# A change to a kernel

A Trainium2 kernel in Tile. Each change is traced through the code before it is run; then its result is given, and at the end why.

## The inputs

From the reference program:

~~~python
D_MODEL = 1024
BATCH = 1
SEQ = 512
DEPTH = 1
MIX_WIDTH = 512
FOX_HEAD_DIM = 64
FOX_HEADS = MIX_WIDTH // FOX_HEAD_DIM
FOX_BLOCK = 128
HGRN_KEY_DIM = 64
HGRN_HEADS = MIX_WIDTH // HGRN_KEY_DIM
HGRN_VAL_DIM = MIX_WIDTH // HGRN_HEADS
HGRN_CHUNK = 64
RWKV_HEAD_DIM = 64
RWKV_HEADS = MIX_WIDTH // RWKV_HEAD_DIM
RWKV_DECAY_RANK = 64
RWKV_ICLR_RANK = 64
RWKV_VRES_RANK = 32
RWKV_GATE_RANK = 128
RWKV_LN_EPS = 64e-5
N_BRANCH = 3
D_FF = 2816
CONV_WIDTH = 3
NORM_EPS = 1e-6
MASK_VALUE = -1e30
LOG_FLOOR = 1e-30
FOX_SIZES = (MIX_WIDTH, MIX_WIDTH, MIX_WIDTH, FOX_HEADS)
HGRN_SIZES = (MIX_WIDTH, MIX_WIDTH, MIX_WIDTH, MIX_WIDTH)
RWKV_SIZES = (MIX_WIDTH, MIX_WIDTH, MIX_WIDTH, RWKV_DECAY_RANK, RWKV_ICLR_RANK, RWKV_GATE_RANK)
GATE_SIZES = (D_MODEL, D_MODEL, D_MODEL)
GROUP_SIZES = (sum(FOX_SIZES), sum(HGRN_SIZES), sum(RWKV_SIZES), sum(GATE_SIZES))
N_IN = sum(GROUP_SIZES)
kernel_name = 'hybrid_fox_hgrn2_rwkv7_block'
_first_inputs = setup_inputs
~~~

The reference program's inputs, by name, type and shape:

~~~text
x: float32 [1, 512, 1024]
c: float32 [1, 1024]
w_ada: float32 [1, 1024, 6144]
b_ada: float32 [1, 6144]
norm1_g: float32 [1, 1024]
norm2_g: float32 [1, 1024]
w_in: float32 [1, 1024, 8456]
fox_b_f: float32 [1, 8]
fox_q_gain: float32 [1, 64]
fox_k_gain: float32 [1, 64]
hgrn_lb: float32 [1, 512]
hgrn_o_gain: float32 [1, 64]
rwkv_mu: float32 [1, 1792]
rwkv_w0: float32 [1, 512]
rwkv_w2: float32 [1, 64, 512]
rwkv_a0: float32 [1, 512]
rwkv_a2: float32 [1, 64, 512]
rwkv_g2: float32 [1, 128, 512]
rwkv_k_k: float32 [1, 512]
rwkv_k_a: float32 [1, 512]
rwkv_r_k: float32 [1, 8, 64]
rwkv_ln_w: float32 [1, 512]
rwkv_ln_b: float32 [1, 512]
rwkv_vres_down: float32 [0, 1024, 32]
rwkv_vres_mu: float32 [0, 32]
rwkv_v0: float32 [0, 512]
rwkv_v2: float32 [0, 32, 512]
w_branch: float32 [1, 3, 512, 1024]
w_out: float32 [1, 1024, 1024]
w_up: float32 [1, 1024, 5632]
conv_w: float32 [1, 3, 5632]
conv_b: float32 [1, 5632]
w_down: float32 [1, 2816, 1024]
~~~

## The kernel

This version passes the check below. Parts that the changes do not touch are left out, as marked.

~~~python
import math
from contextlib import ExitStack
import concourse.bass as bass
import concourse.tile as tile
from concourse import mybir
from concourse._compat import with_exitstack
F32 = mybir.dt.float32
F32R = mybir.dt.float32r
I32 = mybir.dt.int32
AF = mybir.ActivationFunctionType
ALU = mybir.AluOpType
AX = mybir.AxisListType
PSUM = bass.MemoryType.PSUM
DRAM = bass.MemoryType.DRAM
D, S, W, DFF = 1024, 512, 512, 2816
FOX0, HG0, RW0, GA0 = 0, 1544, 3592, 5384
EXPM = math.exp(-0.5)
CONST_COLS = [("ident", 128), ("gmask0", 128), ("gmask1", 128), ("bones", 128),
              ("hind32", 32), ("half16", 2), ("half32", 2), ("id64", 64), ("sel8", 8), ("i16", 256), ("causal", 512)]
CONST_OFF, _o = {}, 0
for _n, _w in CONST_COLS:
    CONST_OFF[_n] = (_o, _o + _w)
    _o += _w
NCONST = _o
LEVELS = (1, 2, 4, 8, 16, 32)
ROWS = [("b_ada", 48), ("norm1_g", 8), ("norm2_g", 8), ("rwkv_mu", 14), ("rwkv_w0", 4), ("rwkv_a0", 4),
        ("rwkv_k_k", 4), ("rwkv_k_a", 4), ("rwkv_r_k", 4), ("rwkv_ln_w", 4), ("rwkv_ln_b", 4),
        ("hgrn_lb", 4), ("fox_q_gain", 1), ("fox_k_gain", 1), ("hgrn_o_gain", 1), ("fox_b_f", 1)]
ROW_OFF, _o = {}, 0
for _n, _w in ROWS:
    ROW_OFF[_n] = _o
    _o += _w
NROWS = _o
NFIRST = 56
@with_exitstack
def block_kernel(ctx: ExitStack, tc: tile.TileContext, I, out, dbg=None, upto=99):
    nc = tc.nc
    sync, v, s, g, pe = nc.sync, nc.vector, nc.scalar, nc.gpsimd, nc.tensor
    P = 128
    cp = ctx.enter_context(tc.tile_pool(name="c", bufs=1))
    hp = ctx.enter_context(tc.tile_pool(name="h", bufs=1))
    wp = ctx.enter_context(tc.tile_pool(name="w", bufs=3))
    bp = ctx.enter_context(tc.tile_pool(name="b", bufs=1))
    dp = ctx.enter_context(tc.tile_pool(name="d", bufs=1, space=DRAM))
    psm = ctx.enter_context(tc.tile_pool(name="psm", bufs=3, space=PSUM))
    psb = ctx.enter_context(tc.tile_pool(name="psb", bufs=5, space=PSUM))
    NP2 = 62
    WB = (3, 6, 6)
    LO_POOL = 3
    ADAB = 4
    ET = mybir.EngineType
    MAN = None
    LAT = (0.5, 2.5)
    MORDER = (1, 0, 2)
    cnt = [0]
    def nm(n):
        cnt[0] += 1
        return f"{n}_{cnt[0]}"
    def T2(n, shape=(P, 512), dt=F32):
        return bp.tile(list(shape), dt, tag="p2", bufs=NP2, name=nm(n))
    def small(n, shape, bufs=2):
        return bp.tile(list(shape), F32, tag="sm_" + n, bufs=bufs, name=nm(n))
    clk = [0.0]
    def mm(o, lhsT, rhs, start=True, stop=True):
        n = rhs.free_size() if hasattr(rhs, "free_size") else math.prod(rhs.shape[1:])
        if rhs.dtype == F32R:
            clk[0] += n / 2400
        else:
            half = (0.5 if lhsT.shape[0] <= 64 else 1.0) * (0.25 if math.prod(lhsT.shape[1:]) <= 32 else 1.0)
            clk[0] += half * max(0.17, n / 600)
        return pe.matmul(o, lhsT=lhsT, rhs=rhs, start=start, stop=stop)
    def transpose(o, i, idn):
        clk[0] += 0.11 if i.shape[0] > 64 else 0.07
        pe.transpose(o, i, idn)
    avail = {}
    def need(*keys):
        for k in keys:
            while k not in avail:
                yield None
        t = max(avail[k][0] for k in keys) - clk[0]
        if t > 0:
            yield t
        return [avail[k][1] for k in keys]
    def post(key, val, lat=0.0):
        avail[key] = (clk[0] + lat, val)
    def run(streams):
        live = [[gen, 0.0, False] for gen in streams]
        while live:
            done = False
            for st in live:
                if st[1] > clk[0] + 1e-9:
                    continue
                c0, n0 = clk[0], len(avail)
                try:
                    lat = next(st[0])
                except StopIteration:
                    live.remove(st)
                    done = True
                    break
                if lat is None and c0 == clk[0] and n0 == len(avail):
                    continue
                lat = lat or 0.0
                st[1] = clk[0] + (lat * LAT[0] + LAT[1] if lat else 0.0)
                done = True
                break
            if not done:
                later = [st[1] for st in live if st[1] > clk[0] + 1e-9]
                assert later, "streams wait for each other"
                clk[0] = min(later)
    def PSM():
        return psm.tile([P, 512], F32, tag="mm", name=nm("mm"))
    def PSB():
        return psb.tile([P, 512], F32, tag="br", name=nm("br"))
    def dump(name, ap_sb, ap_dram):
        if dbg is not None and name in dbg:
            sync.dma_start(ap_dram(dbg[name]), ap_sb)
    def bc(ap, axis, shape):
        return ap.unsqueeze(axis).broadcast_to(list(shape))
    def as3(t, b):
        return t.rearrange("p (a b) -> p a b", b=b)
    ET = mybir.EngineType
    if MAN:
        ctx.enter_context(tc.manual_schedule(engines=MAN))
    con = cp.tile([P, NCONST], F32, name="con")
    lmask = cp.tile([P, 6, 64], I32, name="lmask")
    last = {}
    def behind(key, emit):
        if key in last:
            with tc.issue_after(last[key]):
                r = emit()
        else:
            r = emit()
        last[key] = r.ins
        return r
    def first_dma(o, i):
        behind("dma", lambda: sync.dma_start(o, i))
    crow = cp.tile([8, P], F32, name="crow")
    first_dma(crow, I["c"].rearrange("l (a b) -> (l a) b", b=P))
    first_dma(con[:, 0:P], I["consts"][:, 0:P])
    def K(n):
        a, b = CONST_OFF[n]
        return con[:, a:b]
    ident = K("ident")
    neghalf = cp.tile([P, 64], F32, name="neghalf")
    g.memset(neghalf, -0.5)
    ones = cp.tile([P, P], F32, name="ones")
    g.memset(ones, 1.0)
    cols = cp.tile([P, NROWS], F32, name="cols")
    def C(n, j=0, k=1):
        o = ROW_OFF[n] + j
        return cols[:, o:o + k]
    def load_rows(names, first):
        q = first_dma if first else g.dma_start
        rows = T2("rows", [P, P])
        if not first:
            g.memset(rows, 0.0)
        base = 0 if first else NFIRST
        for n, w in names:
            o = ROW_OFF[n] - base
            src = I[n]
            if n == "fox_b_f":
                q(rows[o:o + 1, 0:8], src)
            elif w == 1:
                for hh in range(2):
                    q(rows[o:o + 1, hh * 64:hh * 64 + 64], src)
            else:
                src = src.rearrange("l (a b) -> (l a) b", b=128) if n != "rwkv_r_k" else src.rearrange(
                    "l (a e) d -> (l a) (e d)", e=2)
                q(rows[o:o + w, :], src)
        return rows
    def put_rows(rows, first):
        a, b = (0, NFIRST) if first else (NFIRST, NROWS)
        ps = PSB()
        pe.transpose(ps[:, 0:b - a], rows[0:b - a, :], ident[0:b - a, 0:b - a])
        v.tensor_copy(cols[:, a:b], ps[:, 0:b - a])
    modc = cp.tile([P, 48], F32, name="modc")
    def ada_load(j, start=False):
        raws = []
        for k in range(8):
            raw = T2("ada") if start else wp.tile([P, 512], F32, tag="ada", bufs=ADAB, name=nm("ada"))
            (first_dma if start else sync.dma_start)(raw, I["w_ada"][0, k * P:(k + 1) * P, j * 512:(j + 1) * 512])
            raws.append(raw)
        return raws
    rows1 = load_rows(ROWS[2:], False)
    ada_raw = {2: ada_load(2, True)}
    rows0 = load_rows(ROWS[:2], True)
    ada_raw[0] = ada_load(0, True)
    xt = [[T2("x") for _ in range(2)] for _ in range(4)]
    for tt in range(4):
        for hf in range(2):
            first_dma(xt[tt][hf], I["x"][0, tt * P:(tt + 1) * P, hf * 512:(hf + 1) * 512])
    ada_raw[3] = ada_load(3, True)
    w_in = I["w_in"][0]
    first_tiles = [RW0 + 12 * P, RW0 + 4 * P, RW0]
    fraw = []
    for c0 in first_tiles:
        raw = wp.tile([P, 4, P], F32, tag="raw", bufs=WB[0], name=nm("raw"))
        first_dma(raw, w_in[0:512, c0:c0 + P].rearrange("(k p) n -> p k n", p=P))
        fraw.append(raw)
    ada_raw[1] = ada_load(1, True)
    for i, c0 in enumerate(first_tiles):
        raw = wp.tile([P, 4, P], F32, tag="raw", bufs=WB[0], name=nm("raw"))
        first_dma(raw, w_in[512:1024, c0:c0 + P].rearrange("(k p) n -> p k n", p=P))
        fraw.append(raw)
    first_dma(con[:, P:], I["consts"][:, P:])
    first_dma(lmask, I["masks"].rearrange("p (a b) -> p a b", b=64))
    ps0 = PSB()
    pe.transpose(ps0[:, 0:8], crow, ident[0:8, 0:8])
    ccol = small("ccol", [P, 8], 1)
    v.tensor_copy(ccol, ps0[:, 0:8])
    cs = small("cs", [P, 8], 1)
    s.activation(cs, ccol, AF.Sigmoid)
    v.tensor_tensor(out=cs, in0=cs, in1=ccol, op=ALU.mult)
    cb = cp.tile([P, 8, 32], F32, name="cb")
    v.tensor_copy(cb, bc(cs, 2, [P, 8, 32]))
    sel = cp.tile([P, 1], F32, name="sel")
    v.tensor_reduce(out=sel, in_=ident.rearrange("p (a b) -> p a b", b=32)[:, :, 0], axis=AX.X, op=ALU.add)
    def ada_put(j, ps):
        v.tensor_tensor(out=modc[:, 4 * j:4 * j + 4], in0=ps[:, 0:4], in1=C("b_ada", 4 * j, 4), op=ALU.add)
    def ada_first(j):
        ps = PSM()
        for k in range(8):
            q = k % 4
            mm(ps[32 * q:32 * q + 32, :], cb[:, k, :], ada_raw[j][k], k < 4, k >= 4)
        part = T2("adap")
        s.activation(part, ps, AF.Copy)
        ps = PSM()
        for q in range(4):
            last["ada"] = mm(ps[:, q:q + 1], part[:, q * P:(q + 1) * P], sel).ins
        ada_put(j, ps)
    def rstd_of(ss, n, eps, dst, w):
        g.tensor_scalar(out=dst, in0=ss, scalar1=1.0 / n, scalar2=eps, op0=ALU.mult, op1=ALU.add)
        g.tensor_tensor(out=dst, in0=dst, in1=neghalf[:, :w], op=ALU.pow)
    hhi = hp.tile([P, 8, 512], F32R, tag="hhi", name="hhi")
    hlo = hp.tile([P, 8, 512], F32R, tag="hlo", name="hlo")
    def normed(xs):
        ss = small("ss", [P, 2], 4)
        for hf in range(2):
            junk = T2("junk")
            last["sq"] = s.activation(junk, xs[hf], AF.Square, accum_out=ss[:, hf:hf + 1]).ins
        v.tensor_tensor(out=ss[:, 0:1], in0=ss[:, 0:1], in1=ss[:, 1:2], op=ALU.add)
        r = small("r", [P, 1], 4)
        rstd_of(ss[:, 0:1], D, 1e-6, r, 1)
        pair = []
        for hf in range(2):
            t = T2("xn")
            last["xn"] = v.tensor_scalar_mul(t, xs[hf], r).ins
            pair.append(t)
        return pair
    def modulation(sc, gname, sc_j, ks):
        v.scalar_tensor_tensor(out=sc[:, ks], in0=modc[:, sc_j + ks.start:sc_j + ks.stop], scalar=1.0,
                               in1=C(gname, ks.start, ks.stop - ks.start), op0=ALU.add, op1=ALU.mult)
    def turned(xn, tts, k):
        ps = PSB()
        for i, tt in enumerate(tts):
            pe.transpose(ps[:, i * P:(i + 1) * P], xn[tt][k // 4][:, (k % 4) * P:(k % 4 + 1) * P], ident)
        return ps
    def modulated(ps, tts, k, sc, sh_j, hi, lo):
        n = len(tts) * P
        tsl = slice(tts[0] * P, tts[0] * P + n)
        hf32 = T2("hf")
        last["mod"] = s.activation(hf32[:, :n], ps[:, :n], AF.Identity, bias=modc[:, sh_j + k:sh_j + k + 1], scale=sc[:, k:k + 1]).ins
        last["hi"] = v.tensor_copy(hi[:, k, tsl], hf32[:, :n]).ins
        v.tensor_tensor(out=lo[:, k, tsl], in0=hf32[:, :n], in1=hi[:, k, tsl].bitcast(F32), op=ALU.subtract)
    nld = [0]
    def split(raw, shape, leng):
        hi = wp.tile(list(shape), F32R, tag="whi", bufs=WB[1], name=nm("whi"))
        lo = wp.tile(list(shape), F32R, tag="wlo", bufs=WB[2], name=nm("wlo"))
        s.activation(hi, raw, AF.Copy)
        (g if leng == "g" else v).tensor_tensor(out=lo, in0=raw, in1=hi.bitcast(F32), op=ALU.subtract)
        return hi, lo
    def load(src, r0, nr, c0, ncol):
        nld[0] += 1
        sh = [P, nr // P, ncol]
        raw = wp.tile(sh, F32, tag="raw", bufs=WB[0], name=nm("raw"))
        sync.dma_start(raw, src[r0:r0 + nr, c0:c0 + ncol].rearrange("(k p) n -> p k n", p=P))
        return split(raw, sh, "g" if nld[0] % LO_POOL == 0 else "v")
    def load4(src, c0, hf):
        hi, lo = load(src, hf * 512, 512, c0, P)
        return [(hi[:, k, :], lo[:, k, :]) for k in range(4)]
    def load8(src, c0):
        return load4(src, c0, 0) + load4(src, c0, 1)
    def mm3(ps, lh, ll, rh, rl, first, last):
        mm(ps, lh, rh, first, False)
        mm(ps, lh, rl, False, False)
        mm(ps, ll, rh, False, last)
    ALLT = list(range(4))
    put_rows(rows0, True)
    ada_first(2)
    ada_first(0)
    xn = [normed(xt[tt]) for tt in range(4)]
    tps = [turned(xn, ALLT, k) for k in range(4)]
    sc1 = small("sc1", [P, 8], 1)
    modulation(sc1, "norm1_g", 8, slice(0, 4))
    for k in range(4):
        modulated(tps[k], ALLT, k, sc1, 0, hhi, hlo)
    fw = []
    for i, raw in enumerate(fraw[:3]):
        with tc.issue_after(last["sq"]), tc.issue_after(last["hi" if i else "xn"]):
            hi, lo = split(raw, [P, 4, P], "v")
        fw.append([(hi[:, k, :], lo[:, k, :]) for k in range(4)])
    fps = []
    ada_first(3)
    tps = [turned(xn, ALLT, k) for k in range(4, 8)]
    ada_first(1)
    modulation(sc1, "norm1_g", 8, slice(4, 8))
    for k in range(4, 8):
        modulated(tps[k - 4], ALLT, k, sc1, 0, hhi, hlo)
    for i in range(3):
        fps.append(PSM())
        for k in range(4):
            mm3(fps[i], fw[i][k][0], fw[i][k][1], hhi[:, k, :], hlo[:, k, :], k == 0, False)
        with tc.issue_after(last["hi"]), tc.issue_after(last["mod"]):
            hi, lo = split(fraw[3 + i], [P, 4, P], "v")
        fw[i] += [(hi[:, k, :], lo[:, k, :]) for k in range(4)]
    with tc.issue_after(last["ada"]):
        put_rows(rows1, False)
    for k in range(8):
        dump("h", hhi[:, k, :].bitcast(F32), lambda d: d[k * P:(k + 1) * P, :])
    HS = [slice(0, 64), slice(64, 128)]
    def chunk_tokens(src, dst):
        ps = PSB()
        for tt in range(4):
            transpose(ps[:, tt * P:(tt + 1) * P], src[:, tt * P:(tt + 1) * P], ident)
        for par in range(2):
            pv = ps[HS[par]].rearrange("p (c e b) -> p c e b", e=2, b=64)
            for hh in range(2):
                for d in dst:
                    s.activation(d(hh, par), pv[:, :, hh, :], AF.Copy)
    def head_rstd(pss, n, eps, dst):
        v.tensor_scalar(out=dst, in0=pss, scalar1=1.0 / n, scalar2=eps, op0=ALU.mult, op1=ALU.add)
        g.tensor_tensor(out=dst, in0=dst, in1=neghalf[:, :dst.shape[-1]], op=ALU.pow)
    def head_spread(rn):
        rnx = T2("rnx")
        v.tensor_copy(as3(rnx, 64), bc(rn, 2, [P, 8, 64]))
        return rnx
    def head_bcast(rnx):
        psr = PSB()
        for tt in range(4):
            transpose(psr[:, tt * P:(tt + 1) * P], rnx[:, tt * P:(tt + 1) * P], ident)
        return psr
    def head_sums(sqs, sums=None):
        n = len(sqs) * P
        ps = PSB()
        for i, sq in enumerate(sqs):
            for q in range(4):
                mm(ps[32 * q:32 * q + 32, i * P:(i + 1) * P], ones[:, 0:32] if sums else K("hind32"), sq[:, q * P:(q + 1) * P])
# ... lines 348 to 350 left out
        ps = PSB()
        for i in range(len(sqs)):
            transpose(ps[:, i * P:(i + 1) * P], t[:, i * P:(i + 1) * P], ident)
        return ps[:, :n].rearrange("p (i q m) -> p i q m", q=4, m=32)
    lbm = small("lbm", [P, 4])
    lbe = small("lbe", [P, 4])
    lbr = small("lbr", [P, 4])
    lb = small("lb", [P, 4])
    omlb = small("omlb", [P, 4])
    v.tensor_tensor(out=lbm, in0=C("hgrn_lb", 0, 4), in1=C("hgrn_lb", 0, 4), op=ALU.subtract)
    s.activation(lbe, lbm, AF.Exp)
    v.reciprocal(lbr, lbe)
    v.tensor_tensor(out=lbr, in0=lbr, in1=lbe, op=ALU.mult)
    v.tensor_tensor(out=lb, in0=lbr, in1=lbr, op=ALU.subtract)
    v.tensor_scalar(out=omlb, in0=lb, scalar1=-1.0, scalar2=1.0, op0=ALU.mult, op1=ALU.add)
    def split_y(y):
        hi, lo = T2("yhi", dt=F32R), T2("ylo", dt=F32R)
        s.activation(hi, y, AF.Copy)
        g.tensor_tensor(out=lo, in0=y, in1=hi.bitcast(F32), op=ALU.subtract)
        return hi, lo
    def hgrn(gi):
        sig, q = yield from need(("hf", gi), ("hq", gi))
        gate = T2("gate")
# ... lines 374 to 410 left out
        V = T2("V", [P, 8, 64])
# ... lines 412 to 416 left out
        ps = PSB()
# ... lines 418 to 420 left out
        mt = T2("M", [P, 8, 64])
# ... lines 422 to 426 left out
        ps = PSB()
# ... lines 428 to 440 left out
        on = T2("on", [P, 8, 64])
# ... lines 442 to 444 left out
        ps = PSB()
# ... lines 446 to 468 left out
    ncum = dp.tile([2, 8, 512], F32, name="ncum")
# ... lines 470 to 475 left out
        ps = PSB()
# ... lines 477 to 484 left out
        ps = PSB()
# ... lines 486 to 492 left out
        s.activation(nz, nz, AF.Ln, bias=1.0)
# ... lines 494 to 503 left out
    def fox_evac(n, gi, ps):
        raw = T2(n)
        s.activation(raw, ps, AF.Copy)
        post((n, gi), raw, 1.0)
    def fox(gi):
# ... lines 509 to 514 left out
        pss = yield from head_sums(sqs)
# ... lines 516 to 518 left out
        QK = []
# ... lines 520 to 537 left out
        ps = PSB()
        for tt in range(4):
            transpose(ps[:, tt * P:(tt + 1) * P], vc[:, tt * P:(tt + 1) * P], ident)
        V = T2("fv")
# ... lines 542 to 544 left out
        for tt in range(4):
            n = (tt + 1) * P
            PTs, Ls = [], []
            for hh in range(2):
                QT, KT = QK[hh], QK[2 + hh]
                ps = PSB()
                mm(ps[:, :n], QT[:, tt * P:(tt + 1) * P], KT[:, :n])
                L = T2("L")
# ... lines 553 to 570 left out
            for hh in range(2):
# ... lines 572 to 574 left out
                PT = T2("PT")
# ... lines 576 to 593 left out
        raw, hi, lo = T2("w2", [64, 512]), T2("w2h", dt=F32R), T2("w2l", [64, 512], F32R)
# ... lines 595 to 601 left out
    ones64 = cp.tile([P, 64], F32, name="ones64")
# ... lines 603 to 609 left out
        s.activation(t, ps, AF.Identity, scale=omu[:, j:j + 1], bias=0.0)
# ... lines 611 to 632 left out
    def f2(ap):
        return ap.rearrange("p a b -> p (a b)")
    def dview(t, off, dims):
        flat = t if len(t.shape) == 1 else t.rearrange("a b -> (a b)")
        base = flat[0:1]
        return bass.AP(base.tensor, base.offset + off, dims)
    def rwkv_a(gi):
# ... lines 640 to 643 left out
        def lowrank(ps, i):
            mm(ps, w2s[i][0][:, gs], L1[i], True, False)
            mm(ps, w2s[i][1][:, gs], L1[i][0:64, :], False, True)
# ... lines 647 to 649 left out
        s.activation(a, psa, AF.Sigmoid, bias=C("rwkv_a0", gi))
# ... lines 651 to 653 left out
        s.activation(sg, psw, AF.Sigmoid, bias=C("rwkv_w0", gi))
        sq = T2("ksq")
        s.activation(sq, kx, AF.Square, scale=C("rwkv_k_k", gi))
        yield 1.5
        rn = small("rn", [P, 8])
        pss = yield from head_sums([sq])
# ... lines 660 to 673 left out
        s.activation(wx, sg, AF.Exp, scale=-EXPM)
        wi = T2("wi")
        s.activation(wi, cum, AF.Exp, scale=EXPM)
        s.activation(cum, cum, AF.Exp, scale=-EXPM)
# ... lines 678 to 685 left out
        AR, BK = [], []
        for hf in range(2):
# ... lines 688 to 701 left out
        G, BT = [[None, None], [None, None]], []
        Ld = T2("Ld", [P, 8, 64])
        for hf in range(2):
# ... lines 705 to 713 left out
        d1 = dp.tile([8 * 8320], F32, tag="d1", bufs=2, name=nm("d1"))
        for hh in range(2):
            sync.dma_start(dview(d1, hh * 4160, [[64, 64], [8320, 8], [1, 64]]), Ld[HS[hh]])
        lt = T2("lt", [64, 2, 16, 16])
        lam, tmp = lt[:, 0], lt[:, 1]
        sync.dma_start(lam, dview(d1, 0, [[1040, 64], [64, 16], [1, 16]]))
        XZ = T2("XZ", [64, 2, 16, 16])
        X = XZ[:, 0, :, :]
# ... lines 722 to 728 left out
        for hh in range(2):
# ... lines 730 to 733 left out
            bt = T2("BT", [P, 8, 64])
            s.activation(bt, as3(ps, 64), AF.Copy)
            BT.append(bt)
            yield 0.0
        yield 4.0
        for st in range(15):
            n, w = 15 - st, st + 1
            v.tensor_tensor(out=tmp[:, 0:n, 0:w], in0=bc(lam[:, st, st + 1:], 2, [64, n, w]),
                            in1=bc(X[:, st, 0:w], 1, [64, n, w]), op=ALU.mult)
            v.tensor_tensor(out=X[:, st + 1:, 0:w], in0=X[:, st + 1:, 0:w], in1=tmp[:, 0:n, 0:w], op=ALU.subtract)
            yield 0.5
        g.tensor_copy(XZ[:, 1, :, :], X.rearrange("p i j -> p j i"))
        d2 = dp.tile([2, 8 * 2048], F32, tag="d2", bufs=2, name=nm("d2"))
        Xc = T2("Xc", [P, 2, 8, 16])
        for x in range(2):
            sync.dma_start(d2[x].rearrange("(s e) -> s e", e=256), XZ[:, x].rearrange("p i j -> p (i j)"))
            sync.dma_start(Xc[:, x], dview(d2, x * 8 * 2048, [[16, 128], [2048, 8], [1, 16]]))
        UV = [T2("UV", [P, 4, 2, 64]) for _ in range(2)]
        MV = [T2("MV", [P, 4, 2, 64]) for _ in range(2)]
        yield 1.0
        chunk_tokens(vx, [lambda hh, par: UV[par][HS[1 - hh], :, hh, :], lambda hh, par: MV[par][HS[1 - hh], :, hh, :]])
        yield 5.0
        Q = [slice(32 * q, 32 * q + 32) for q in range(4)]
# ... lines 757 to 761 left out
        ps = PSB()
# ... lines 763 to 765 left out
        Y16 = T2("Y16", [P, 8, 32])
        s.activation(Y16, ps[:, 0:256].rearrange("p (c j) -> p c j", j=32), AF.Copy)
        yield 0.6
        ps = PSB()
# ... lines 770 to 774 left out
        XZ32 = T2("XZ32", [P, 2, 8, 32])
        v.tensor_tensor(out=XZ32, in0=XZ16, in1=ps.rearrange("p (x c j) -> p x c j", x=2, j=32), op=ALU.subtract)
        yield 0.8
        Z64 = T2("Z64", [P, 8, 64])
        v.tensor_tensor(out=Z64.rearrange("p c (b j) -> p c b j", b=2), in0=bc(XZ32[:, 1], 2, [P, 8, 2, 32]),
                        in1=K("half32").unsqueeze(1).unsqueeze(3).broadcast_to([P, 8, 2, 32]), op=ALU.mult)
        ps = PSB()
# ... lines 782 to 785 left out
        for hh in range(2):
            s.activation(Y32[Q[2 * hh + 1]], ps[Q[2 * hh + 1], 0:256].rearrange("p (c j) -> p c j", j=32), AF.Copy)
        yield 0.8
        ps = PSB()
# ... lines 790 to 792 left out
        for hh in range(2):
            v.tensor_scalar(out=Z64[Q[2 * hh], :, 32:64], in0=ps[Q[2 * hh], 0:256].rearrange("p (c j) -> p c j", j=32),
                            scalar1=-1.0, scalar2=0.0, op0=ALU.mult, op1=ALU.add)
            for hf in range(2):
                s.activation(G[hh][hf][HS[hh], :, 0:64], AR[hf][HS[hh], :, 0, :], AF.Copy)
        post(("A", gi), (G, BT, AR, UV, MV, Z64, wc, bv), 1.2)
        yield 0.0
    def rwkv_b(gi):
        gs = slice(gi * P, (gi + 1) * P)
        (G, BT, AR, UV, MV, Z64, wc, bv), = yield from need(("A", gi))
        ot = T2("ot", [P, 8, 64])
        xst = T2("xst", [P, 4, 2, 64])
        for c in range(8):
            hf, cl = c // 4, c % 4
            uv, mv = UV[c % 2][:, c // 2], MV[c % 2][:, c // 2]
            ps = PSB()
            for hh in range(2):
                ho = HS[1 - hh]
                if c > 0:
                    mm(ps[HS[hh], 0:64], G[hh][hf][:, cl, 0:64], mv[:, hh, :])
                else:
                    mm(ps[HS[hh], 0:64], G[hh][hf][ho, cl, 0:64], uv[ho, hh, :])
            xs = xst[:, cl, 0, :]
            v.tensor_copy(xs, ps[:, 0:64])
            if 0 < c < 7:
                for hh in range(2):
# ... lines 819 to 821 left out
            for hh in range(2):
                mm(ps[HS[hh], 64:128], Z64[HS[hh], c, :], xs[HS[hh], :])
            for hh in range(2):
                v.tensor_scalar(out=uv[HS[hh], hh, :], in0=ps[HS[hh], 64:128], scalar1=-1.0, scalar2=0.0,
# ... lines 826 to 839 left out
            for hh in range(2):
                hs = HS[hh]
                o = ps[hs, 192:256]
                if c > 0:
                    mm(o, AR[hf][hs, cl, 1, :], mv[hs, hh, :], True, False)
                mm(o, G[hh][hf][:, cl, 64:128], uv[:, hh, :], c == 0, True)
            s.activation(ot[:, c, :], ps[:, 192:256], AF.Copy)
            yield 0.3
        post(("chained", gi), None)
        sm = small("gsum", [P, 8])
        v.tensor_reduce(out=sm, in_=ot, axis=AX.X, op=ALU.add, negate=True)
        v.tensor_scalar(out=sm, in0=sm, scalar1=1.0 / 64, scalar2=0.0, op0=ALU.mult, op1=ALU.add)
# ... lines 852 to 856 left out
        yield 0.7
        vr = small("gvar", [P, 8])
        v.tensor_reduce(out=vr, in_=sq, axis=AX.X, op=ALU.add)
        head_rstd(vr, 64, 64e-5, vr)
# ... lines 861 to 864 left out
        ps = PSB()
# ... lines 866 to 870 left out
        y = T2("yr")
        s.activation(y, ps, AF.Identity, scale=C("rwkv_ln_w", gi), bias=C("rwkv_ln_b", gi))
        yield 0.7
        v.tensor_tensor(out=y, in0=y, in1=bv, op=ALU.add)
        v.tensor_tensor(out=y, in0=y, in1=psg, op=ALU.mult)
        yield 1.2
        dump("yr", y, lambda d: d[gi * P:(gi + 1) * P, :])
        post(("y", 2, gi), y, 0.0)
    gt1 = [T2("gt1") for _ in range(2)]
    gt2 = [T2("gt2") for _ in range(2)]
    mg = []
    def proj(c0, evac, *arg, after=None):
        def compute(w):
            ps = PSM()
            for k in range(8):
                mm3(ps, w[k][0], w[k][1], hhi[:, k, :], hlo[:, k, :], k == 0, k == 7)
                yield 0.0
            evac(*arg, ps)
        return lambda: load8(w_in, c0), compute, after
    def gate_evac(key, ps):
        t = T2("gt")
        s.activation(t, ps, AF.Sigmoid)
        post(key, t)
    def ysplit(i):
        def compute(_):
            for k in range(4):
                y, = yield from need(("y", i, k))
                hi, lo = T2("yhi", dt=F32R), T2("ylo", dt=F32R)
                s.activation(hi, y, AF.Copy)
                (g if k % 2 else v).tensor_tensor(out=lo, in0=y, in1=hi.bitcast(F32), op=ALU.subtract)
                post(("ys", i, k), (hi, lo))
        return lambda: None, compute, [("y", i, k) for k in range(4)]
    def merge(i, mt, first):
        def compute(w):
            whi, wlo = w
            y = []
            for k in range(4):
                y += yield from need(("ys", i, k))
            ps = PSM()
            for k in range(4):
                mm3(ps, whi[:, k, :], wlo[:, k, :], y[k][0], y[k][1], k == 0, k == 3)
                yield 0.0
            gt, = yield from need(("gate", i, mt))
            if first:
                mg.append(T2("mg"))
                v.tensor_tensor(out=mg[mt], in0=ps, in1=gt, op=ALU.mult)
            else:
                v.tensor_tensor(out=gt, in0=ps, in1=gt, op=ALU.mult)
                g.tensor_tensor(out=mg[mt], in0=mg[mt], in1=gt, op=ALU.add)
        return lambda: load(I["w_branch"][0, i], 0, 512, mt * P, P), compute, [("y", i, k) for k in range(4)] + [("gate", i, mt)]
    def ada_stream():
        yield 60.0
        for j in (6, 7, 8, 9, 4, 5, 10, 11):
            raws = ada_load(j)
            acc = T2("adac")
            yield 3.0
            for k in range(8):
                if k == 0:
                    v.tensor_scalar(out=acc, in0=raws[k], scalar1=cs[:, 0:1], scalar2=0.0, op0=ALU.mult, op1=ALU.add)
                else:
                    v.scalar_tensor_tensor(out=acc, in0=raws[k], scalar=cs[:, k:k + 1], in1=acc, op0=ALU.mult, op1=ALU.add)
                yield 3.0
            if 6 <= j < 10:
                pss = yield from head_sums([acc], "ones32")
                v.tensor_tensor(out=modc[:, 4 * j:4 * j + 4], in0=pss[:, 0, :, 0], in1=C("b_ada", 4 * j, 4), op=ALU.add)
            else:
                bb = T2("bb")
                sync.dma_start(bb, I["b_ada"][0:1, j * 512:(j + 1) * 512].partition_broadcast(P)[:, 0, :])
                ps = PSB()
                mm(ps, ones, acc)
                dst = (gt1 if j < 6 else gt2)[j % 2]
                v.tensor_tensor(out=dst, in0=ps, in1=bb, op=ALU.add)
            yield 3.0
    def big(jobs):
        def pick():
            for i, job in enumerate(jobs):
                if all(k in avail for k in job[2]):
                    del jobs[i]
                    return job, job[0]()
            return None
        nxt = None
        while jobs or nxt:
            if nxt is None:
                nxt = pick()
            if nxt is None:
                yield None
                continue
            cur, nxt = nxt, pick()
            yield from cur[0][1](cur[1])
            yield 0.0
    def proj_rest(i, n, j):
        def compute(_):
            for k in range(4):
                w = fw[i][4 + k]
                mm3(fps[i], w[0], w[1], hhi[:, 4 + k, :], hlo[:, 4 + k, :], False, k == 3)
                yield 0.0
            rwkv_evac(n, j, fps[i])
        return lambda: None, compute, []
    jobs = [proj_rest(0, "rwa", 12), proj_rest(1, "rk", 4), proj_rest(2, "rr", 0)]
    for gi in range(4):
        def gate(n):
            return [(n, gi - 1)] if gi else []
        for n, j in (("rk", 4 + gi), ("rr", gi), ("rv", 8 + gi))[0 if gi else 2:]:
            jobs.append(proj(RW0 + j * P, rwkv_evac, n, j, after=gate("rwkv_a")))
        for n, o in (("hf", 512), ("hq", 0), ("hi", 1024), ("hg", 1536)):
            jobs.append(proj(HG0 + o + gi * P, hgrn_evac, n, gi, after=gate("hgrn")))
        if gi == 0:
            jobs.append(proj(RW0 + 13 * P, rwkv_evac, "rg", 13, after=[]))
        for n, o in (("fq", 0), ("fk", 512), ("fv", 1024)):
            jobs.append(proj(FOX0 + o + gi * P, fox_evac, n, gi, after=gate("fox")))
    first, late = True, [("fox", 3)]
    for i in MORDER:
        jobs.append(ysplit(i))
        jobs += [proj(GA0 + i * D + mt * P, gate_evac, ("gate", i, mt), after=late) for mt in range(8)]
        late = late + [("y", i, k) for k in range(4)]
        jobs += [merge(i, mt, first) for mt in range(8)]
        first = False
    def each(f):
        for gi in range(4):
            post((f.__name__, gi), None)
            yield from f(gi)
    def foxes():
        yield from fox_decay()
        yield from each(fox)
    run([each(rwkv_b), each(rwkv_a), each(hgrn), foxes(), ada_stream(), big(jobs)])
    for k in range(8):
        dump("mg", mg[k], lambda d: d[k * P:(k + 1) * P, :])
    mhi = hp.tile([P, 8, 512], F32R, tag="hhi", name="mhi")
    mlo = hp.tile([P, 8, 512], F32R, tag="hlo", name="mlo")
    for k in range(8):
        s.activation(mhi[:, k, :], mg[k], AF.Copy)
        v.tensor_tensor(out=mlo[:, k, :], in0=mg[k], in1=mhi[:, k, :].bitcast(F32), op=ALU.subtract)
    wo = []
    for k in range(8):
        for q in range(2):
            raw = wp.tile([P, 512], F32, tag="raw", bufs=WB[0], name=nm("wo"))
            sync.dma_start(raw, I["w_out"][0, k * P:(k + 1) * P, q * 512:(q + 1) * 512])
            hi, lo = T2("wohi", dt=F32R), T2("wolo", dt=F32R)
            s.activation(hi, raw, AF.Copy)
            (g if q else v).tensor_tensor(out=lo, in0=raw, in1=hi.bitcast(F32), op=ALU.subtract)
            wo.append((hi, lo))
    x1 = [[T2("x1") for _ in range(2)] for _ in range(4)]
    for tt in range(4):
        for hf in range(2):
            sync.dma_start(x1[tt][hf], I["x"][0, tt * P:(tt + 1) * P, hf * 512:(hf + 1) * 512])
    for tt in range(4):
        tsl = slice(tt * P, (tt + 1) * P)
        for q in range(2):
            ps = PSM()
            for k in range(8):
                mm3(ps, mhi[:, k, tsl], mlo[:, k, tsl], wo[2 * k + q][0], wo[2 * k + q][1], k == 0, k == 7)
            t = T2("t1")
            v.tensor_tensor(out=t, in0=ps, in1=gt1[q], op=ALU.mult)
            xs = x1[tt][q]
            g.tensor_tensor(out=xs, in0=xs, in1=t, op=ALU.add)
    for tt in range(4):
        for q in range(2):
            dump("x1", x1[tt][q], lambda d: d[tt * P:(tt + 1) * P, q * 512:(q + 1) * 512])
    h2hi = hp.tile([P, 8, 512], F32R, tag="hhi", name="h2hi")
    h2lo = hp.tile([P, 8, 512], F32R, tag="hlo", name="h2lo")
    xn = [normed(x1[tt]) for tt in range(4)]
    sc2 = small("sc2", [P, 8], 1)
    modulation(sc2, "norm2_g", 32, slice(0, 8))
    for k in range(8):
        modulated(turned(xn, ALLT, k), ALLT, k, sc2, 24, h2hi, h2lo)
    cw_rows = T2("cw_rows", [44, 4, 128])
    s.dma_start(cw_rows[:, 0:3, :], I["conv_w"][0].rearrange("w (j p) -> j w p", p=P))
    s.dma_start(cw_rows[:, 3, :], I["conv_b"][0].rearrange("(j p) -> j p", p=P))
    cw = cp.tile([P, 4, 44], F32, name="cw")
    ps = PSB()
    for i in range(4):
        pe.transpose(ps[:, i * 44:(i + 1) * 44], cw_rows[:, i, :], ident[0:44, 0:44])
    v.tensor_copy(cw, as3(ps[:, 0:176], 44))
    w_up = I["w_up"][0]
    ACT = []
    for j in range(22):
        us = []
        for part in range(2):
            jj = part * 22 + j
            w = load8(w_up, jj * P)
            ps = PSM()
            for k in range(8):
                mm3(ps, w[k][0], w[k][1], h2hi[:, k, :], h2lo[:, k, :], k == 0, k == 7)
            u = T2("u")
            s.activation(u, ps, AF.Identity, scale=cw[:, 2, jj:jj + 1], bias=cw[:, 3, jj:jj + 1])
            v.scalar_tensor_tensor(out=u[:, 1:], in0=ps[:, :511], scalar=cw[:, 1, jj:jj + 1], in1=u[:, 1:], op0=ALU.mult, op1=ALU.add)
            v.scalar_tensor_tensor(out=u[:, 2:], in0=ps[:, :510], scalar=cw[:, 0, jj:jj + 1], in1=u[:, 2:], op0=ALU.mult, op1=ALU.add)
            us.append(u)
        sg = T2("sg")
        s.activation(sg, us[1], AF.Sigmoid)
        v.tensor_tensor(out=us[1], in0=us[1], in1=sg, op=ALU.mult)
        v.tensor_tensor(out=us[0], in0=us[0], in1=us[1], op=ALU.mult)
        ahi, alo = T2("ahi", dt=F32R), T2("alo", dt=F32R)
        s.activation(ahi, us[0], AF.Copy)
        v.tensor_tensor(out=alo, in0=us[0], in1=ahi.bitcast(F32), op=ALU.subtract)
        ACT.append((ahi, alo))
    acc = [PSM() for _ in range(3)] + [PSB() for _ in range(5)]
    w_down = I["w_down"][0]
    for k in range(22):
        for q in range(2):
            whi, wlo = load(w_down, k * P, P, q * 512, 512)
            for tt in range(4):
                tsl = slice(tt * P, (tt + 1) * P)
                mm3(acc[tt * 2 + q], ACT[k][0][:, tsl], ACT[k][1][:, tsl], whi[:, 0, :], wlo[:, 0, :], k == 0, k == 21)
    for tt in range(4):
        for q in range(2):
            t = T2("t2")
            v.tensor_tensor(out=t, in0=acc[tt * 2 + q], in1=gt2[q], op=ALU.mult)
            xs = x1[tt][q]
            v.tensor_tensor(out=t, in0=xs, in1=t, op=ALU.add)
            sync.dma_start(out[0, tt * P:(tt + 1) * P, q * 512:(q + 1) * 512], t)
def _constants(np):
    i = np.arange(128)
    c = {}
    c["ident"] = np.eye(128)
    sp, tp = i[:, None] % 64, i[None, :] % 64
    rho = i[None, :] >= 64
    m = np.where(rho, sp <= tp, sp < tp).astype(np.float64)
    off = (i[:, None] % 64) // 16 != (i[None, :] % 64) // 16
    for hh in range(2):
        own = (i[:, None] // 64 == hh) & (i[None, :] < 64)
        c[f"gmask{hh}"] = np.where(own & ~off, 0.0, m)
    c["half16"] = (i[:, None] % 32) // 16 == np.arange(2)[None, :]
    c["half32"] = (i[:, None] % 64) // 32 == np.arange(2)[None, :]
    c["bones"] = (i[:, None] // 64) == (i[None, :] // 64)
    c["hind32"] = (i[:, None] // 64) == np.arange(32)[None, :]
    c["id64"] = (i[:, None] % 64) == np.arange(64)[None, :]
    c["sel8"] = (i[:, None] % 32) == np.arange(8)[None, :]
    c["i16"] = np.broadcast_to(np.eye(16).reshape(1, 256), (128, 256))
    c["causal"] = np.concatenate([np.zeros((128, 384)), np.where(i[None, :] > i[:, None], -1e30, 0.0)], axis=1)
    con = np.concatenate([np.asarray(c[n], np.float32).reshape(128, w) for n, w in CONST_COLS], axis=1)
    masks = []
    s_, t_ = i[:, None] % 64, np.arange(64)[None, :]
    for mm in LEVELS:
        masks.append((s_ // (2 * mm) == t_ // (2 * mm)) & (t_ % (2 * mm) >= mm) & (s_ % (2 * mm) < mm))
    return np.ascontiguousarray(con), np.ascontiguousarray(np.concatenate(masks, axis=1).astype(np.int32))
_INS = ['x', 'c', 'w_ada', 'b_ada', 'norm1_g', 'norm2_g', 'w_in', 'fox_b_f', 'fox_q_gain', 'fox_k_gain',
        'hgrn_lb', 'hgrn_o_gain', 'rwkv_mu', 'rwkv_w0', 'rwkv_w2', 'rwkv_a0', 'rwkv_a2', 'rwkv_g2',
        'rwkv_k_k', 'rwkv_k_a', 'rwkv_r_k', 'rwkv_ln_w', 'rwkv_ln_b', 'w_branch', 'w_out', 'w_up',
        'conv_w', 'conv_b', 'w_down']
def kernel(**inputs):
    import numpy as _np
# ... lines 1113 to 1120 left out
    for name, a in feeds.items():
        arrays[f"in_{name}_dram"] = a
        aps[name] = nc.dram_tensor(f"in_{name}_dram", a.shape, _mybir.dt.from_np(a.dtype), kind="ExternalInput").ap()
    out = nc.dram_tensor("out_0_dram", (1, S, D), F32, kind="ExternalOutput").ap()
# ... lines 1125 to 1129 left out
~~~

## The check

Each version is built for the chip and then run in the instruction-level simulator with its race detector on. The run must end, and the outputs must be finite and agree with the reference within bounds. A version can fail by a data race, a semaphore race, a deadlock, NaN or inf, wrong values, a read of memory that it has not written, or a refusal by the build. The simulator fills memory that was never written with NaN and refuses most reads of bytes that still belong to an earlier tile. Tile gives a tile its slot at its first write; tiles of one tag take their slots in the order in which the code first writes them, while other ready work may be reordered; a deadlock over slots is found when the kernel is built.

## Change 1, to the kernel above

~~~diff
--- before.py
+++ after.py
@@ -44,10 +44,9 @@
     dp = ctx.enter_context(tc.tile_pool(name="d", bufs=1, space=DRAM))
     psm = ctx.enter_context(tc.tile_pool(name="psm", bufs=3, space=PSUM))
     psb = ctx.enter_context(tc.tile_pool(name="psb", bufs=5, space=PSUM))
-    NP2 = 62
+    NP2 = 66
     WB = (3, 6, 6)
     LO_POOL = 3
-    ADAB = 4
     ET = mybir.EngineType
     MAN = None
     LAT = (0.5, 2.5)
@@ -177,7 +176,7 @@
     def ada_load(j, start=False):
         raws = []
         for k in range(8):
-            raw = T2("ada") if start else wp.tile([P, 512], F32, tag="ada", bufs=ADAB, name=nm("ada"))
+            raw = T2("ada")
             (first_dma if start else sync.dma_start)(raw, I["w_ada"][0, k * P:(k + 1) * P, j * 512:(j + 1) * 512])
             raws.append(raw)
         return raws
@@ -900,7 +899,19 @@
                 (g if k % 2 else v).tensor_tensor(out=lo, in0=y, in1=hi.bitcast(F32), op=ALU.subtract)
                 post(("ys", i, k), (hi, lo))
         return lambda: None, compute, [("y", i, k) for k in range(4)]
-    def merge(i, mt, first):
+    mhl, wo = [], []
+    def wo_job(k):
+        def compute(_):
+            for q in range(2):
+                raw = wp.tile([P, 512], F32, tag="raw", bufs=WB[0], name=nm("wo"))
+                sync.dma_start(raw, I["w_out"][0, k * P:(k + 1) * P, q * 512:(q + 1) * 512])
+                hi, lo = T2("wohi", dt=F32R), T2("wolo", dt=F32R)
+                s.activation(hi, raw, AF.Copy)
+                (g if q else v).tensor_tensor(out=lo, in0=raw, in1=hi.bitcast(F32), op=ALU.subtract)
+                wo.append((hi, lo))
+            yield 0.0
+        return lambda: None, compute, [("gate", MORDER[2], 7)]
+    def merge(i, mt, first, final):
         def compute(w):
             whi, wlo = w
             y = []
@@ -916,7 +927,12 @@
                 v.tensor_tensor(out=mg[mt], in0=ps, in1=gt, op=ALU.mult)
             else:
                 v.tensor_tensor(out=gt, in0=ps, in1=gt, op=ALU.mult)
-                g.tensor_tensor(out=mg[mt], in0=mg[mt], in1=gt, op=ALU.add)
+                (v if final else g).tensor_tensor(out=mg[mt], in0=mg[mt], in1=gt, op=ALU.add)
+            if final:
+                hi, lo = T2("mhi", dt=F32R), T2("mlo", dt=F32R)
+                s.activation(hi, mg[mt], AF.Copy)
+                v.tensor_tensor(out=lo, in0=mg[mt], in1=hi.bitcast(F32), op=ALU.subtract)
+                mhl.append((hi, lo))
         return lambda: load(I["w_branch"][0, i], 0, 512, mt * P, P), compute, [("y", i, k) for k in range(4)] + [("gate", i, mt)]
     def ada_stream():
         yield 60.0
@@ -983,7 +999,10 @@
         jobs.append(ysplit(i))
         jobs += [proj(GA0 + i * D + mt * P, gate_evac, ("gate", i, mt), after=late) for mt in range(8)]
         late = late + [("y", i, k) for k in range(4)]
-        jobs += [merge(i, mt, first) for mt in range(8)]
+        for mt in range(8):
+            if i == MORDER[2]:
+                jobs.append(wo_job(mt))
+            jobs.append(merge(i, mt, first, i == MORDER[2]))
         first = False
     def each(f):
         for gi in range(4):
@@ -995,44 +1014,51 @@
     run([each(rwkv_b), each(rwkv_a), each(hgrn), foxes(), ada_stream(), big(jobs)])
     for k in range(8):
         dump("mg", mg[k], lambda d: d[k * P:(k + 1) * P, :])
-    mhi = hp.tile([P, 8, 512], F32R, tag="hhi", name="mhi")
-    mlo = hp.tile([P, 8, 512], F32R, tag="hlo", name="mlo")
-    for k in range(8):
-        s.activation(mhi[:, k, :], mg[k], AF.Copy)
-        v.tensor_tensor(out=mlo[:, k, :], in0=mg[k], in1=mhi[:, k, :].bitcast(F32), op=ALU.subtract)
-    wo = []
-    for k in range(8):
-        for q in range(2):
-            raw = wp.tile([P, 512], F32, tag="raw", bufs=WB[0], name=nm("wo"))
-            sync.dma_start(raw, I["w_out"][0, k * P:(k + 1) * P, q * 512:(q + 1) * 512])
-            hi, lo = T2("wohi", dt=F32R), T2("wolo", dt=F32R)
-            s.activation(hi, raw, AF.Copy)
-            (g if q else v).tensor_tensor(out=lo, in0=raw, in1=hi.bitcast(F32), op=ALU.subtract)
-            wo.append((hi, lo))
     x1 = [[T2("x1") for _ in range(2)] for _ in range(4)]
     for tt in range(4):
         for hf in range(2):
             sync.dma_start(x1[tt][hf], I["x"][0, tt * P:(tt + 1) * P, hf * 512:(hf + 1) * 512])
-    for tt in range(4):
+    h2 = [hp.tile([P, 8, 512], F32R, tag=n, name="h2" + n) for n in ("hhi", "hlo")]
+    sc2 = small("sc2", [P, 8], 1)
+    modulation(sc2, "norm2_g", 32, slice(0, 8))
+    xn = [None] * 4
+    def out_mm(ps, tt, q, k):
         tsl = slice(tt * P, (tt + 1) * P)
-        for q in range(2):
-            ps = PSM()
-            for k in range(8):
-                mm3(ps, mhi[:, k, tsl], mlo[:, k, tsl], wo[2 * k + q][0], wo[2 * k + q][1], k == 0, k == 7)
-            t = T2("t1")
-            v.tensor_tensor(out=t, in0=ps, in1=gt1[q], op=ALU.mult)
-            xs = x1[tt][q]
-            g.tensor_tensor(out=xs, in0=xs, in1=t, op=ALU.add)
+        mm3(ps, mhl[k][0][:, tsl], mhl[k][1][:, tsl], wo[2 * k + q][0], wo[2 * k + q][1], k == 0, k == 7)
+    def out_evac(ps, tt, q):
+        t = T2("t1")
+        v.tensor_tensor(out=t, in0=ps, in1=gt1[q], op=ALU.mult)
+        xs = x1[tt][q]
+        (v if tt == 3 else g).tensor_tensor(out=xs, in0=xs, in1=t, op=ALU.add)
+        if q == 1:
+            xn[tt] = normed(x1[tt])
+    def norm_half(i):
+        tts = [2 * i, 2 * i + 1]
+        for k in range(8):
+            ps = turned(xn, tts, k)
+            hf32 = T2("hf")
+            tsl = slice(i * 256, i * 256 + 256)
+            s.activation(hf32[:, 0:256], ps[:, 0:256], AF.Identity, bias=modc[:, 24 + k:25 + k], scale=sc2[:, k:k + 1])
+            v.tensor_copy(h2[0][:, k, tsl], hf32[:, 0:256])
+            (g if k % 2 else v).tensor_tensor(out=h2[1][:, k, tsl], in0=hf32[:, 0:256], in1=h2[0][:, k, tsl].bitcast(F32),
+                                              op=ALU.subtract)
+    tiles = [(tt, q) for tt in range(4) for q in range(2)]
+    pss = [PSM() for _ in range(3)]
+    for k in range(8):
+        for ps, (tt, q) in zip(pss, tiles):
+            out_mm(ps, tt, q, k)
+    for ps, (tt, q) in zip(pss, tiles):
+        out_evac(ps, tt, q)
+    for i, (tt, q) in enumerate(tiles[3:]):
+        ps = PSM()
+        for k in range(8):
+            out_mm(ps, tt, q, k)
+        out_evac(ps, tt, q)
+        if (tt, q) == (2, 1):
+            norm_half(0)
     for tt in range(4):
         for q in range(2):
             dump("x1", x1[tt][q], lambda d: d[tt * P:(tt + 1) * P, q * 512:(q + 1) * 512])
-    h2hi = hp.tile([P, 8, 512], F32R, tag="hhi", name="h2hi")
-    h2lo = hp.tile([P, 8, 512], F32R, tag="hlo", name="h2lo")
-    xn = [normed(x1[tt]) for tt in range(4)]
-    sc2 = small("sc2", [P, 8], 1)
-    modulation(sc2, "norm2_g", 32, slice(0, 8))
-    for k in range(8):
-        modulated(turned(xn, ALLT, k), ALLT, k, sc2, 24, h2hi, h2lo)
     cw_rows = T2("cw_rows", [44, 4, 128])
     s.dma_start(cw_rows[:, 0:3, :], I["conv_w"][0].rearrange("w (j p) -> j w p", p=P))
     s.dma_start(cw_rows[:, 3, :], I["conv_b"][0].rearrange("(j p) -> j p", p=P))
@@ -1042,15 +1068,27 @@
         pe.transpose(ps[:, i * 44:(i + 1) * 44], cw_rows[:, i, :], ident[0:44, 0:44])
     v.tensor_copy(cw, as3(ps[:, 0:176], 44))
     w_up = I["w_up"][0]
+    def up_mm(w, ps, tsl):
+        for k in range(8):
+            mm3(ps[:, tsl], w[k][0], w[k][1], h2[0][:, k, tsl], h2[1][:, k, tsl], k == 0, k == 7)
+    begun = []
+    for jj in (0, 22, 1):
+        begun.append((load8(w_up, jj * P), PSM()))
+        up_mm(*begun[-1], slice(0, 256))
+    norm_half(1)
+    for b in begun:
+        up_mm(*b, slice(256, 512))
     ACT = []
     for j in range(22):
         us = []
         for part in range(2):
             jj = part * 22 + j
-            w = load8(w_up, jj * P)
-            ps = PSM()
-            for k in range(8):
-                mm3(ps, w[k][0], w[k][1], h2hi[:, k, :], h2lo[:, k, :], k == 0, k == 7)
+            if begun:
+                ps = begun.pop(0)[1]
+            else:
+                w = load8(w_up, jj * P)
+                ps = PSM()
+                up_mm(w, ps, slice(0, 512))
             u = T2("u")
             s.activation(u, ps, AF.Identity, scale=cw[:, 2, jj:jj + 1], bias=cw[:, 3, jj:jj + 1])
             v.scalar_tensor_tensor(out=u[:, 1:], in0=ps[:, :511], scalar=cw[:, 1, jj:jj + 1], in1=u[:, 1:], op0=ALU.mult, op1=ALU.add)
@@ -1066,18 +1104,23 @@
         ACT.append((ahi, alo))
     acc = [PSM() for _ in range(3)] + [PSB() for _ in range(5)]
     w_down = I["w_down"][0]
-    for k in range(22):
+    KT = 19
+    def down_mm(k, q, tt, w):
+        tsl = slice(tt * P, (tt + 1) * P)
+        mm3(acc[tt * 2 + q], ACT[k][0][:, tsl], ACT[k][1][:, tsl], w[0][:, 0, :], w[1][:, 0, :], k == 0, k == 21)
+    for k in range(KT):
         for q in range(2):
-            whi, wlo = load(w_down, k * P, P, q * 512, 512)
+            w = load(w_down, k * P, P, q * 512, 512)
             for tt in range(4):
-                tsl = slice(tt * P, (tt + 1) * P)
-                mm3(acc[tt * 2 + q], ACT[k][0][:, tsl], ACT[k][1][:, tsl], whi[:, 0, :], wlo[:, 0, :], k == 0, k == 21)
-    for tt in range(4):
-        for q in range(2):
+                down_mm(k, q, tt, w)
+    ws = [[load(w_down, k * P, P, q * 512, 512) for k in range(KT, 22)] for q in range(2)]
+    for q in range(2):
+        for tt in range(4):
+            for k in range(KT, 22):
+                down_mm(k, q, tt, ws[q][k - KT])
             t = T2("t2")
             v.tensor_tensor(out=t, in0=acc[tt * 2 + q], in1=gt2[q], op=ALU.mult)
-            xs = x1[tt][q]
-            v.tensor_tensor(out=t, in0=xs, in1=t, op=ALU.add)
+            v.tensor_tensor(out=t, in0=x1[tt][q], in1=t, op=ALU.add)
             sync.dma_start(out[0, tt * P:(tt + 1) * P, q * 512:(q + 1) * 512], t)
 def _constants(np):
     i = np.arange(128)
~~~

### Trace

1. The diff, hunk by hunk:
   - `NP2` goes from 62 to 66, and `ADAB` is removed.
   - `ada_load` takes every `raw` from tag `p2`.
   - New `mhl`, `wo` and `wo_job(k)`. Each job uses two `raw` slots and four `p2` tiles.
   - `merge` gains `final`, which adds on `v` and writes `mhi`/`mlo` as `p2` tiles.
   - The job list interleaves `wo_job(mt)` with the last branch's merges.
   - The out projection is rewritten with `out_mm`, `out_evac`, `norm_half` and `h2` (tags `hhi`/`hlo`). Three PSM banks are interleaved.
   - The up projection begins with three tiles done in column halves.
   - The down projection is split at `KT = 19`, with six weight pairs held.

2. Space. Four more `p2` slots of 512 fp32 add 4 × 2048 = 8192 bytes per partition. The removed `ada` tag had 4 × 2048 = 8192 bytes. `mhl` and `wo` live in `p2`, and `h2` reuses the `hp` tags. The net change is 0 bytes, so no space refusal comes from here.

3. Are `mhl` and `wo` in the order that `out_mm` indexes? `pick` takes the first job whose keys are in `avail`. All `wo_job`s wait for `("gate", 2, 7)`, so they run in list order, and `wo[2 * k + q]` matches. The merges of branch 2 share the four `("y", 2, k)` keys and differ only by gate. Gates are posted in order 0..7, so `mhl` is appended in order of `mt`. One case of lookahead remains: while gate 7 is current but not yet posted, `merge(2,0)` can be picked before `wo_job(0)`. That swaps two different lists only, and neither index moves.

4. Can a final merge run before the merge of branch 0 at the same `mt`? Gates of branch 2 need all `("y", 1, k)` and `("y", 0, k)`. With those present, every gate and merge of branches 1 and 0 stands earlier in the list and is chosen earlier. At lookahead past gate(0,7), `merge(0,0)` is already available. So `mg[mt]` holds two branches before `final` adds the third, and `hi`/`lo` are taken after that add.

5. `p2` slots in the last merges. At the start: `mg` 8, gates 8, split y 8, `gt1`/`gt2` 4, total 28. Each trip adds four wo tiles and two mhl tiles and drops one gate and one mg, net +4. Trip 0 ends at 32, trip 3 at 44. Trip 7 starts at 56, goes to 60 after wo, 62 with mhl, then back to 60. When the split y tiles go, 52 remain: 32 + 16 + 4. All of it is at most 66.

6. What if rwkv is late and all eight `wo_job`s run first? Gates 8, mg 8, the four gt tiles and wo 32 make 52, beside the working set of `rwkv_b(3)`, whose lines are partly left out. The printed chain steps in `rwkv_b` after c = 0 write into `uv`, `mv`, `xst` and `ot`, which by then already have slots. They can proceed while a `wohi` waits, and they free the G, BT, AR, UV and MV tiles. After that the split adds 8, giving 60, and a merge peaks at 62. The printed part shows no cycle.

7. `p2` in the out projection. 52 + 8 `x1` = 60. After `out_evac` of (0,1), (1,1) and (2,1) there are three `xn` pairs: 66 slots, all live. `norm_half(0)` then writes `hf32`, a 67th tile. Is this a deadlock? The transposes of `turned` for k = 0, 1, 2, 3 write only PSB, which has 5 slots, and need no `p2` tile. After k = 3, `xn[0][0]` and `xn[1][0]` have had their last reads, since k ≥ 4 uses `[k // 4]` = 1. Two `p2` slots come free, and `hf32` for k = 0 takes one. The `p2` first writes are kept in order, and the transposes are other ready work. Each `hf32` is then free after its copy and subtract. The (3,0) matmuls, in PSM, also free `wo[2k]` tiles without any `p2` tile. Before that point the count at (2,1) is 60 + 4 + 1 for `t1`, which is 65; the junk tiles are also 65. No cycle.

8. The eight `ada` raws in `p2` during the streams. Earlier the ada loads held 4 private slots; now 8 raws share a pool that grew by 4. The raws are freed by `v` operations into `acc`, whose slot is taken at k = 0. The peak beside them depends on fox, hgrn and `rwkv_b`, whose lines are partly left out, so the sum cannot be formed. The stream yields 60.0 first, a wait of 60 × 0.5 + 2.5 = 32.5 clock units, so these loads land beside the working sets of the three branches. No printed line shows a cycle; a residue of doubt remains.

9. PSUM in the out projection. `pss` takes three PSM banks with k interleaved. The Trainium skill's PSUM page says the starting matmul clears written bits over its own bank and written quadrants. The three groups lie in three banks, so none clears another's. Later tiles take one bank each, after evacuation.

10. PSUM in the halves of the up projection. `up_mm(..., slice(0, 256))` ends with k == 7 before `slice(256, 512)` starts with k == 0 in the same bank. The second start clears bits, not data, and the first half gets no further matmul, so its finished sums stay. The activations read `ps` only after both halves. The `begun` order 0, 22, 1 matches `jj` at j = 0 (0, 22) and j = 1 part 0 (1). The next, jj = 23, is loaded afresh.

11. Weight slots. Three `load8` calls hold 6 `whi` and 6 `wlo`, exactly `WB[1]` and `WB[2]`. `raw` rotates, because each split consumes it at once. `norm_half(1)` needs PSB and `p2` only; PSM is full at 3 and nothing asks for a fourth until `begun[0]` is evacuated. In the down projection, `ws` holds 2 × 3 = 6 pairs, again exact, and the k < 19 pairs free themselves by matmuls already in code.

12. Reads before writes. The first read of `h2` takes columns 0:256, written for all eight k by `norm_half(0)`. Columns 256:512 come from `norm_half(1)` before the second `up_mm`. `xn[0]` and `xn[1]` exist at `norm_half(0)`, and `xn[3]` is set at (3,1). `modc` 32..39 comes from ada j = 8 and the shift 24..31 from j = 6 and 7, all emitted inside `run`. The last reads of the old `hhi` are the gate projections, ahead of the first write of `h2`.

13. Down sums and operands. `acc` starts at k = 0, continues through 18, then 19 to 21 with stop at 21. Each of the eight banks is evacuated after its own k = 21. For `ACT`, 44 tiles + `x1` 8 + `gt2` 2 = 54 plus a few working tiles, below 66. The new `g` operations touch only SBUF, and PSUM reads stay on `v` and `s`. `KT` is a name local to `fox` as well, with no clash.

14. Weighing. Order, banks, halves, weight slots and initialisation all close. The riskiest new access is the 67th `p2` tile, `hf32` in `norm_half(0)`, closed by `xn[tt][k // 4]` with four `turned` tiles fitting the five PSB slots. The remaining threat is a slot deadlock from the ada raws of step 8, which the printed lines do not establish. The forecast is that the version passes.

Verdict before the run: it passes the check (chance of passing: 76 in 100).

### Result

The version passed the check.

## Why change 1 passed

A near version deadlocked:

~~~text
DeadlockException: Deadlock detected!
Tile sg_2118_10139 (needed by I-10140, InstActivation from kernel.py::1104) is waiting for a slot of tag 'p2' of pool 'b' (bufs=62); all of that tag's slots are held by ahi_1803_8650, ahi_1815_8703, ahi_1834_8793, ahi_1853_8883, ahi_1872_8973, ahi_1891_9063, ahi_1910_9153, ahi_1929_9243, ahi_1948_9333, ahi_1967_9423, ahi_1986_9513, ahi_2005_9603, ahi_2024_9693, ahi_2043_9783, ahi_2062_9873, ahi_2081_9963, ahi_2100_10053, alo_1804_8651, alo_1816_8704, alo_1835_8794, alo_1854_8884, alo_1873_8974, alo_1892_9064, alo_1911_9154, alo_1930_9244, alo_1949_9334, alo_1968_9424, alo_1987_9514, alo_2006_9 [cut]
[cut]
~~~

From that version to this one (the hunks that bear on the fault; 2 others are left out):

~~~diff
--- before.py
+++ after.py
@@ -45,8 +45,7 @@
     psm = ctx.enter_context(tc.tile_pool(name="psm", bufs=3, space=PSUM))
     psb = ctx.enter_context(tc.tile_pool(name="psb", bufs=5, space=PSUM))
-    NP2 = 62
+    NP2 = 66
     WB = (3, 6, 6)
     LO_POOL = 3
-    ADAB = 4
     ET = mybir.EngineType
     MAN = None
@@ -931,9 +930,8 @@
                 (v if final else g).tensor_tensor(out=mg[mt], in0=mg[mt], in1=gt, op=ALU.add)
             if final:
-                if mt == 0:
-                    for n in ("hhi", "hlo"):
-                        mhl.append(hp.tile([P, 8, 512], F32R, tag=n, name="m" + n))
-                s.activation(mhl[0][:, mt, :], mg[mt], AF.Copy)
-                v.tensor_tensor(out=mhl[1][:, mt, :], in0=mg[mt], in1=mhl[0][:, mt, :].bitcast(F32), op=ALU.subtract)
+                hi, lo = T2("mhi", dt=F32R), T2("mlo", dt=F32R)
+                s.activation(hi, mg[mt], AF.Copy)
+                v.tensor_tensor(out=lo, in0=mg[mt], in1=hi.bitcast(F32), op=ALU.subtract)
+                mhl.append((hi, lo))
         return lambda: load(I["w_branch"][0, i], 0, 512, mt * P, P), compute, [("y", i, k) for k in range(4)] + [("gate", i, mt)]
     def ada_stream():
@@ -1017,10 +1015,9 @@
     for k in range(8):
         dump("mg", mg[k], lambda d: d[k * P:(k + 1) * P, :])
-    mhi, mlo = mhl
     x1 = [[T2("x1") for _ in range(2)] for _ in range(4)]
     for tt in range(4):
         for hf in range(2):
             sync.dma_start(x1[tt][hf], I["x"][0, tt * P:(tt + 1) * P, hf * 512:(hf + 1) * 512])
-    h2 = []
+    h2 = [hp.tile([P, 8, 512], F32R, tag=n, name="h2" + n) for n in ("hhi", "hlo")]
     sc2 = small("sc2", [P, 8], 1)
     modulation(sc2, "norm2_g", 32, slice(0, 8))
@@ -1038,7 +1035,4 @@
     def norm_half(i):
         tts = [2 * i, 2 * i + 1]
-        if not h2:
-            for n in ("2hi", "2lo"):
-                h2.append([T2("h" + n, dt=F32R) for _ in range(8)])
         for k in range(8):
             ps = turned(xn, tts, k)
@@ -1046,6 +1040,6 @@
             tsl = slice(i * 256, i * 256 + 256)
             s.activation(hf32[:, 0:256], ps[:, 0:256], AF.Identity, bias=modc[:, 24 + k:25 + k], scale=sc2[:, k:k + 1])
-            v.tensor_copy(h2[0][k][:, tsl], hf32[:, 0:256])
-            (g if k % 2 else v).tensor_tensor(out=h2[1][k][:, tsl], in0=hf32[:, 0:256], in1=h2[0][k][:, tsl].bitcast(F32),
+            v.tensor_copy(h2[0][:, k, tsl], hf32[:, 0:256])
+            (g if k % 2 else v).tensor_tensor(out=h2[1][:, k, tsl], in0=hf32[:, 0:256], in1=h2[0][:, k, tsl].bitcast(F32),
                                               op=ALU.subtract)
     tiles = [(tt, q) for tt in range(4) for q in range(2)]
@@ -1077,5 +1071,5 @@
     def up_mm(w, ps, tsl):
         for k in range(8):
-            mm3(ps[:, tsl], w[k][0], w[k][1], h2[0][k][:, tsl], h2[1][k][:, tsl], k == 0, k == 7)
+            mm3(ps[:, tsl], w[k][0], w[k][1], h2[0][:, k, tsl], h2[1][:, k, tsl], k == 0, k == 7)
     begun = []
     for jj in (0, 22, 1):
~~~

The place most likely to break was tag `p2` at the up projection, where `ACT` keeps two tiles per `j` until the down projection.

The near version put h2 there: `h2.append([T2("h" + n, dt=F32R) for _ in range(8)])`, 16 tiles that the up matmuls of every `j` read. Its message lists 17 `ahi` tiles. With their partners that is 34. Adding 16 h2, 8 `x1` and 2 `gt2` gives 60, and the two `u` tiles make 62, the printed `bufs=62`. The waiting `sg` is the 63rd. The message is cut before the h2 and `x1` names, so those are counted from the code. The need at `j = 21`, 42 + 16 + 8 + 2 = 68 before temporaries, exceeds 66 as well, so `NP2 = 66` alone would not save it (not run).

This version writes `h2 = [hp.tile([P, 8, 512], F32R, tag=n, name="h2" + n) ...]`, in the `hhi`/`hlo` slots. In exchange the 16 `mhl` tiles sit in `p2`, but they are dead before `ACT` grows. At `j = 21`, `p2` holds 42 + 8 + 2 = 52, plus two `u`, `sg`, `ahi` and `alo`: 57 of 66.

The rule, from the message and the code: tiles live together in one tag must not exceed its slots, and one that has to wait must have a holder that can still be released.

On a chip. No chip run of this version is shown, and a pass in the simulator leaves that open.

The trace in hindsight. Step 13 decides it: 44 + 8 + 2 = 54 in `p2`, with h2 outside. Step 7's 60, 66 and 67th tile recount correctly; four `turned` tiles fit five PSB slots, and the (3,0) matmuls free 16 `wo` tiles.

One slip, harmless: step 12 says "`modc` 32..39 comes from ada j = 8". `modc[:, 4 * j:4 * j + 4]` gives 32..35 for `j = 8` and 36..39 for `j = 9`; both are in the list, inside `run`.

Steps 6 and 8 leaned on left-out working sets in `rwkv_b`, fox and hgrn. The pass settles their slot doubt for the build, since such a deadlock is found there.

To carry over. When tiles move between a shared tag and a pool of their own, add up all tiles of that tag live at once in every later phase, above all where a list such as `ACT` grows while operands of every trip stay live.
